# A change to a kernel

A Trainium2 kernel in raw Bass. Each change is traced through the code before it is run; then its result is given, and at the end why.

## The inputs

From the reference program:

~~~python
D_MODEL = 1024
BATCH = 1
SEQ = 512
DEPTH = 1
HEAD_DIM = 64
N_HEADS_A = 8
N_KV_A = 2
N_HEADS_B = 8
N_KV_B = 2
WIDTH_A = N_HEADS_A * HEAD_DIM
WIDTH_B = N_HEADS_B * HEAD_DIM
MIX_WIDTH = WIDTH_A + WIDTH_B
Q_BLOCK = 128
WINDOW = 128
GRID_W = 64
ROPE_THETA = 10000.0
EPS = 1e-6
D_FF = ((8 * D_MODEL + 3 * 256 - 1) // (3 * 256)) * 256
IN_COLS = (N_HEADS_A + 2 * N_KV_A + N_HEADS_B + 2 * N_KV_B) * HEAD_DIM
SPLITS = tuple(int(s) for s in np.cumsum([WIDTH_A, N_KV_A * HEAD_DIM, N_KV_A * HEAD_DIM,
                                           WIDTH_B, N_KV_B * HEAD_DIM])[:])
PLE_DIM = 256
D_POOL = D_MODEL // 2
POOL_WINDOWS = (2, 4, 8, 16)
N_POOL_GROUPS = len(POOL_WINDOWS)
POOL_GROUP_DIM = D_POOL // N_POOL_GROUPS
SB_HEADS = 8
SB_HEAD_DIM = 64
D_SB = SB_HEADS * SB_HEAD_DIM
D_FF_2 = ((8 * D_MODEL // 3 + 255) // 256) * 256
D_IN = D_POOL + 3 * D_SB + 2 * D_MODEL
RMS_EPS = 1e-6
_drawn_inputs = setup_inputs
def setup_inputs(seed=0):
    out = dict(first_inputs(seed))
    for name, value in second_inputs(seed + 1).items():
        if name != "x":
            out[name + "_2"] = value
    return out
def setup_inputs(seed=0):
    import zlib
    import numpy as np
    out = dict(_drawn_inputs(seed))
    spreads = {}
    factors = {'sink_b': 8.0,
     'norm_mix_2': 7.882,
     'pool_scale_2': 8.0,
     'norm_ffn_2': 19.236,
     'norm_ple_2': 64.0,
     'norm_final_2': 7.431,
     'p_2': 3.765,
     'w_ple_gate_2': 5.641,
     'w_ple_proj_2': 3.772}
    for name, (base, spread) in spreads.items():
        noise = np.random.default_rng([zlib.crc32(name.encode()), seed]).standard_normal(out[name].shape)
        drawn = base * np.exp(spread * noise) if base else spread * noise
        out[name] = __import__('jax').numpy.asarray(drawn.astype(out[name].dtype))
    for name, factor in factors.items():
        out[name] = (out[name] * factor).astype(out[name].dtype)
    return out
~~~

## The kernel

This version passes the check below. Parts that the changes do not touch are left out, as marked.

~~~python
D = 1024
S = 512
P = 128
KD = D // P
FF = 2816
KF = FF // P
HD = 64
NH = 8
NB = S // P
EPS = 1e-6
SCALE = HD ** -0.5
POOL_WINDOWS = (2, 4, 8, 16)
# ... lines 13 to 43 left out
G_QN = sum(GAIN_W)
G_KN = G_QN + 1
G_QROT, G_KROT = G_QN + 2, G_QN + 3
G_SINK = G_QN + 4
G_COLS = G_SINK + NH
# ... lines 49 to 51 left out
C_HONE, C_MASK = C1_AT, C1_AT + 2 * P
C_COSA, C_SINA, C_COSB, C_SINB = (C1_AT + 4 * P + S * i for i in range(4))
C_COLS = C_SINB + S
SINK_AT = 3 * P
# ... lines 56 to 67 left out
STEPS = [(0, 2 * c + n, b, 0, NB) for c in range(NH // 2) for b in range(NB) for n in range(2)] + [
    (1, 2 * c + n, b, max(b - 1, 0), min(b + 2, NB)) for c in range(NH // 2) for b in range(NB) for n in range(2)]
def build(nc, xT, x, pT, weights, gains, consts, out):
    import concourse.bass as bass
    from concourse import mybir
    from contextlib import ExitStack
# ... lines 74 to 77 left out
    ctx = ExitStack()
    with ctx:
        def sb(name, shape, dt=f32, stack=ctx):
            return stack.enter_context(nc.sbuf_tensor(name, shape, dt))
        def sem(name):
            return ctx.enter_context(nc.semaphore(name))
        sb("first_row", [P, 224])
        X = sb("X", [P, KD, S])
        with ExitStack() as landing:
            w_raw = [sb(f"w_raw{i}", [P, RAW], stack=landing) for i in range(SLOTS)]
        w_lo = [sb(f"w_lo{i}", [P, RAW], f32r) for i in range(SLOTS)]
        with ExitStack() as attention:
            sb("w_hi_first", [P, 2, RAW], stack=attention)
            PT3 = sb("PT3", [P, NB, S], stack=attention)
        w_hi = [sb(f"w_hi{i}", [P, RAW], f32r) for i in range(SLOTS)]
        with ExitStack() as late_projection:
            sb("PP_front", [P, 4, S], stack=late_projection)
            wl = sb("wl", [P, 4, 2, 2 * P], f32r, late_projection)
        PP = sb("PP", [P, KD, S])
        with ExitStack() as first_block:
            p_hi = sb("p_hi", [P, 2, S], f32r, first_block)
            p_lo = sb("p_lo", [P, 2, S], f32r, first_block)
        OB = sb("OB", [P, 4, S])
        ident = sb("ident", [P, P])
        ones = sb("ones", [P, P])
        gain = sb("gain", [P, G_COLS])
        stat = sb("stat", [P, 5, NB])
        sb("row_end", [P, 16])
        with ExitStack() as mixer:
            wq_raw = sb("wq_raw", [P, 4 * P], stack=mixer)
        with ExitStack() as mixer:
            wq_lo = sb("wq_lo", [P, 4 * P], f32r, mixer)
# ... lines 110 to 115 stand in the diff
        factors_sb = sb("factors_sb", [P, S])
        with ExitStack() as lowpart:
            h_lo = sb("h_lo", [P, KD, S], f32r, lowpart)
        F = sb("F", [P, KD, S])
        with ExitStack() as highpart:
            OT = sb("OT", [P, 8, S], stack=highpart)
        h_hi = sb("h_hi", [P, KD, S], f32r)
        with ExitStack() as st:
            with ExitStack() as st2:
                F1 = sb("F1", [P, KD, S], stack=st2)
                wp_raw = sb("wp_raw", [P, RAW], stack=st2)
                wp_hi = sb("wp_hi", [P, RAW], f32r, st2)
                wp_lo = sb("wp_lo", [P, RAW], f32r, st2)
            QA = sb("QA", [P, NH // 2, S], stack=st)
            QB = sb("QB", [P, NH // 2, S], stack=st)
            KA = sb("KA", [P, 2, S], stack=st)
            KB = sb("KB", [P, 2, S], stack=st)
            prob = sb("prob", [P, 3, S], stack=st)
            VA = sb("VA", [P, NB, P], stack=st)
            VB = sb("VB", [P, NB, P], stack=st)
            with ExitStack() as st2:
                c1 = sb("c1", [P, C_COLS - C1_AT], stack=st2)
            sb("c1_head", [P, C_COSA - C1_AT], stack=st)
            sb("c1_tables", [P, 4 * S], stack=st)
            PT = sb("PT", [P, 2, NB, S], stack=st)
            ysq = sb("ysq", [P, 2, S], stack=st)
            rt = sb("rt", [P, 5, S], stack=st)
            ident_r = sb("ident_r", [P, P], f32r, st)
            mask_r = sb("mask_r", [P, 2, P], f32r, st)
            nmax = sb("nmax", [P, 64], stack=st)
            den = sb("den", [P, 64], stack=st)
            rden = sb("rden", [P, 64], stack=st)
        with ExitStack() as st:
            mid_hi = sb("mid_hi", [P, KF, S], f32r, st)
# ... lines 150 to 155 stand in the diff
                with ExitStack() as st3:
                    E2 = sb("E2", [P, 2, 1280], stack=st3)
                with ExitStack() as st3:
                    A2 = sb("A2", [P, 2, 1280], stack=st3)
                E2_lo = sb("E2_lo", [P, 2, 1280], f32r, st2)
                E2_hi = sb("E2_hi", [P, 2, 1280], f32r, st2)
            with ExitStack() as st2:
                pl_hi = sb("pl_hi", [P, 4, S], f32r, st2)
                pl_lo = sb("pl_lo", [P, 4, S], f32r, st2)
            with ExitStack() as st2:
                m_hi = sb("m_hi", [P, KD, S], f32r, st2)
                m_lo = sb("m_lo", [P, KD, S], f32r, st2)
            sb("mixer_room", [P, 3 * 4 * S + 4 * 1280], stack=st)
            GA = sb("GA", [P, KD, S], stack=st)
            GB = sb("GB", [P, KD, S], stack=st)
# ... lines 171 to 176 stand in the diff
        ps = ctx.enter_context(nc.psum_tensor("ps", [P, 8, S], f32))
        R_BANK, SS_BANK, STEP_BANK = 4, 5, 6
        HSUM_BANK, SIDE_BANK = 6, 7
        raw_landed = [sem(f"raw_landed{i}") for i in range(SLOTS)]
        wp_landed, wp_hi_ready, wp_lo_ready, wl_lo_ready = (
            sem(n) for n in ("wp_landed", "wp_hi_ready", "wp_lo_ready", "wl_lo_ready"))
        gate_ready = sem("gate_ready")
        zeroed = sem("zeroed")
        hi_ready, lo_ready = sem("hi_ready"), sem("lo_ready")
        first_landed = [sem(f"first_landed{q}") for q in range(4)]
        first_hi, first_lo = sem("first_hi"), sem("first_lo")
        wq_landed, wq_hi_ready, wq_lo_ready = (sem(n) for n in ("wq_landed", "wq_hi_ready", "wq_lo_ready"))
        pool_done, pool_out = sem("pool_done"), sem("pool_out")
        group_done = sem("group_done")
        evac_act, evac_dve = sem("evac_act"), sem("evac_dve")
        x_landed = [sem(f"x_landed{i}") for i in range(5)]
        rows_landed = [sem(f"rows_landed{b}") for b in range(NB)]
        gain_landed, c0_landed, c1_landed, c2_landed, p_landed = (
            sem(n) for n in ("gain_landed", "c0_landed", "c1_landed", "c2_landed", "p_landed"))
        p_hi_ready, p_lo_ready = sem("p_hi_ready"), sem("p_lo_ready")
        dve_self, act_self = sem("dve_self"), sem("act_self")
        ysq_ready, hsum_done, hvar_ready, hguess_ready, hroot_ready, hwide_ready, hspread, v_ready = (
            sem(n) for n in ("ysq_ready", "hsum_done", "hvar_ready", "hguess_ready",
                             "hroot_ready", "hwide_ready", "hspread", "v_ready"))
        vtr_done, roped, keys_ready = sem("vtr_done"), sem("roped"), sem("keys_ready")
# ... lines 202 to 210 stand in the diff
        sink_ready = sem("sink_ready")
        sig_ready, merged, m_hi_ready, m_lo_ready = (sem(n) for n in ("sig_ready", "merged", "m_hi_ready", "m_lo_ready"))
        x_new = [sem(f"x_new{i}") for i in range(3)]
        silu_ready, prod_ready, prod_hi, prod_lo = (
            sem(n) for n in ("silu_ready", "prod_ready", "prod_hi_ready", "prod_lo_ready"))
        half_done, half_in, half_added = sem("half_done"), sem("half_in"), sem("half_added")
        x_scaled, last_scaled, turned = sem("x_scaled"), sem("last_scaled"), sem("turned")
        out_ready, out_act, out_stored = sem("out_ready"), sem("out_act"), sem("out_stored")
        class Count:
            def __init__(self, sem, base=0):
                self.sem, self.base = sem, base
            def __call__(self, n):
                return self.sem, self.base + n
# ... lines 224 to 235 left out
        class Norm:
            def __init__(self, n, kind, before):
# ... lines 238 to 242 left out
                tiles = [sq[:, 0, :], sq[:, 1, :], hf[:, 0, :], hf[:, 1, :]]
# ... lines 244 to 297 left out
        PT_slots = [PT[:, 0, :, :], PT[:, 1, :, :], w_raw[2][:, :].rearrange("p (k s) -> p k s", k=NB), PT3[:, :, :]]
        x_rows = PT[:, :, :, :].rearrange("p i b s -> p (i b s)")
        y_last = [sq[:, 1, :], hf[:, 0, :], hf[:, 1, :], sq[:, 0, :]]
# ... lines 301 to 309 left out
        def tr_bank(s):
            return 4 + (s + 1) % 2
        def out_bank(c):
            return 6 if c < 7 else 5
        def roped_upto(j):
            return sum(c not in V1 for c in ORDER1[:j + 1])
        HALF = S // 2
        def half_of(i):
            return slice(i * HALF, (i + 1) * HALF)
        GATE_BANKS, SUM_BANKS = (3, 6), (5, 7)
        TURNED_BANKS = ((0, 3), (1, 5), (4, 6), (2, 7))
        TURNED = [(0, 0), (1, 0), (2, 0), (3, 0), (0, 1), (1, 1), (2, 1), (3, 1)]
        def gcol(name, k):
# ... lines 323 to 328 stand in the diff
            return raw_landed[u % SLOTS], 16 * (u // SLOTS + (u % SLOTS > 0))
        def quarter(t, q):
            return t[:, q * RAW // 4:(q + 1) * RAW // 4]
        def tiles_of(u):
            if U_DOWN1 <= u < U_IN2 or U_DOWN2 <= u < U_PLEG:
                return DOWN_TILES
            return 16
        @block.sync
        def _(sp):
            def load(u):
                slot, width = u % SLOTS, tiles_of(u) * P
                if u >= SLOTS:
                    sp.wait_ge(group_done, USED[u - SLOTS])
                if u == U_OUT1 + 2:
                    sp.wait_ge(av_done, NH)
# ... lines 344 to 353 left out
            for b in range(NB):
# ... lines 355 to 359 left out
            for u in range(U_OUT1 + SLOTS, N_UNITS):
                load(u)
                if u == U_IN2 + SLOTS - 1:
                    sp.dma_start(E2[:, 0, 0:3 * P], consts[:, C_TRI:C_TRI + 3 * P]).then_inc(c2_landed, 16)
# ... lines 364 to 372 left out
            sp.wait_ge(out_stored, 16 * 2 * NB)
        @block.gpsimd
        def _(pool):
            def sum_squares(nm):
                if nm.kind == "split":
                    pool.wait_ge(*nm.before.total(1))
                    pool.wait_ge(*nm.squares(1))
                    for j in range(1, nm.pooled):
                        pool.wait_ge(*nm.squares(j + 1))
                        if j > 1:
                            pool.wait_ge(*nm.summed(j - 1))
                        nc.gpsimd.tensor_tensor(sqsum[:, :], nm.squared[0] if j == 1 else sqsum[:, :], nm.squared[j],
                                                ALU.add).then_inc(nm.summed.sem, 1)
                    return
                if nm.before is not None:
                    pool.wait_ge(*nm.before.total(1))
                nc.gpsimd.memset(sqsum[:, :], 0.0).then_inc(nm.summed.sem, 1)
                for j in range(nm.sums - 1):
                    pool.wait_ge(*nm.squares(j + 1))
# ... lines 392 to 408 stand in the diff
        def _(pe):
            def mm(out, lhsT, rhs, start=True, stop=True, loose=False):
                return nc.tensor.matmul(out, lhsT, rhs, start=start, stop=stop, skip_group_check=loose)
            def three(bank, slot, t, hi, lo, start, stop):
                whi = (wp_hi if slot is None else w_hi[slot])[:, t * P:(t + 1) * P]
                wlo = (wp_lo if slot is None else w_lo[slot])[:, t * P:(t + 1) * P]
                mm(ps[:, bank, :], whi, hi, start, False)
                mm(ps[:, bank, :], whi, lo, False, False)
                return mm(ps[:, bank, :], wlo, hi, False, stop)
            def wait_bank(phase, j):
                if BEFORE[phase, j]:
                    e, n = BEFORE[phase, j]
                    pe.wait_ge(evac_act if e == "A" else evac_dve, n)
            def group(slot, t0, ks, bank, hi, lo, start=True, stop=True, ready=None, hooks={}):
                for n, k in enumerate(ks):
                    if n in hooks:
                        hooks[n]()
                    if ready is not None:
                        pe.wait_ge(ready[0], ready[1] + k + 1)
# ... lines 428 to 430 left out
            def first_units(phase, u, units, ks, hi, lo, readies, before={}, per=2):
                for n, (k, ready) in enumerate(zip(ks, readies)):
                    if n in before:
                        before[n]()
                    pe.wait_ge(*ready)
# ... lines 436 to 456 left out
            def total(nm):
                for src, ready, n in ((sqsum[:, :], nm.summed, nm.n), (sq[:, (nm.n - 1) % 2, :], nm.squares, nm.n)):
                    pe.wait_ge(*ready(n))
                    for b in range(NB):
                        last = mm(ps[:, nm.ss_bank, b * P:(b + 1) * P], src[:, b * P:(b + 1) * P], ones[:, :],
                                  ready is nm.summed and b == 0, True, loose=True)
                last.then_inc(nm.total.sem, 1)
            def sum_part(nm, j):
# ... lines 465 to 468 left out
                src = sqsum[:, :] if j < nm.pooled else nm.squared[j]
                for b in range(NB):
                    last = mm(ps[:, nm.ss_bank, b * P:(b + 1) * P], src[:, b * P:(b + 1) * P], ones[:, :],
                              j < nm.pooled and b == 0, True, loose=True)
# ... lines 473 to 476 left out
            def wide_total(nm):
                pe.wait_ge(*nm.summed(nm.sums))
                mm(ps[:, nm.ss_bank, :], ones[:, :], sqsum[:, :]).then_inc(nm.total.sem, 1)
            def spread(out, b):
                return nc.tensor.transpose(out, stat[:, 3, b:b + 1].to_broadcast([P, P]), ident[:, :])
            def spread_heads(n):
# ... lines 483 to 489 left out
                for b in range(NB):
# ... lines 491 to 493 left out
            def factor(nm):
                pe.wait_ge(*nm.root(1))
                if nm.before is not None:
                    pe.wait_ge(*nm.before.factor_used)
                for b in range(NB):
# ... lines 499 to 501 left out
            def item(j):
                c = ORDER1[j]
                if c in V1:
# ... lines 505 to 507 left out
                    for b in range(NB):
# ... lines 509 to 512 left out
                if c in NORMED:
# ... lines 514 to 519 left out
                    at = C_HONE - C1_AT
                    for b in range(NB):
                        o = 8 * n + 2 * b
                        last = mm(ps[:, HSUM_BANK, o:o + 2], ysq[:, n % 2, b * P:(b + 1) * P], c1[:, at:at + P:HD],
                                  n == 0 and b == 0, True, loose=True)
                    last.then_inc(hsum_done, 1)
            def scores(t):
# ... lines 527 to 544 left out
                at = SINK_AT - w if kind else 0
                if kind:
                    pe.wait_ge(sink_ready, 2 * (t - 16) + 2)
                if kind:
                    for n in range(2):
                        bank = ps[:, (2 * t + n) % 4, at:at + w].rearrange("p (j c) -> p j c", c=P)
                        if k1 - k0 == 3:
                            mm(bank[:, 0:3:2, :], ident_r[:, :], mask_r[:, :, :], True, False, loose=True)
                        elif b:
                            mm(bank[:, 0, :], ident_r[:, :], mask_r[:, 0, :], True, False, loose=True)
                        else:
                            mm(bank[:, 1, :], ident_r[:, :], mask_r[:, 1, :], True, False, loose=True)
                for n in range(2):
                    r = slice(HD * n, HD * n + HD)
                    last = mm(ps[:, (2 * t + n) % 4, at:at + w], q[r, c, b * P:(b + 1) * P],
                              k[r, (c // 2 + n) % 2, k0 * P:k1 * P], kind == 0, True, loose=True)
# ... lines 561 to 563 left out
            for _ in range(WARM):
                mm(ps[:, SIDE_BANK, 0:P], zeros, zeros)
# ... lines 566 to 593 left out
            def weighted(c, n):
                if n == 0:
                    if c == NH - 1:
# ... lines 597 to 602 left out
                order = ([(kb, 0, NB) for kb in range(NB)] if 2 * c < NH else
                         [(1, 0, 3), (0, 0, 2), (2, 1, 4), (3, 2, 4)])
                kb, q0, q1 = order[n]
                for g in (2 * c, 2 * c + 1):
                    r, v, kv = HD * (g % 2), (VA if g < NH else VB), (g % NH) // 4
                    part = mm(ps[r:r + HD, out_bank(c), q0 * P:q1 * P], v[:, kb, kv * HD:(kv + 1) * HD],
                              PT_slots[g % 4][:, kb, q0 * P:q1 * P], n == 0, n == len(order) - 1, loose=True)
# ... lines 610 to 612 left out
            for s, (kind, h, b, k0, k1) in enumerate(STEPS):
# ... lines 614 to 628 left out
                for kb in range(k0, k1):
                    last = nc.tensor.transpose(ps[:, tr_bank(s), (kb - k0) * P:(kb - k0 + 1) * P],
                                               prob[:, s % 3, (kb - k0) * P:(kb - k0 + 1) * P], ident[:, :])
# ... lines 632 to 656 left out
            def ple_late(j):
                pe.wait_ge(wl_lo_ready, 1)
                wait_bank("plel", j)
                for k in range(2):
                    whi, wlo = (wl[:, j, part, k * P:(k + 1) * P] for part in range(2))
                    bank = ps[:, BANK["plel", j], :]
                    mm(bank, whi, p_hi[:, k, :], k == 0, False)
                    mm(bank, whi, p_lo[:, k, :], False, False)
                    last = mm(bank, wlo, p_hi[:, k, :], False, k == 1)
# ... lines 666 to 692 left out
            def vee(i):
# ... lines 694 to 696 left out
                for b in range(NB):
# ... lines 698 to 704 left out
            def pool_map(i, bank):
                pe.wait_ge(wq_lo_ready, 1)
                pe.wait_ge(pl_lo_ready, i + 1)
                wt = slice(i * P, (i + 1) * P)
                mm(ps[:, bank, :], wq_hi[:, wt], pl_hi[:, i, :], True, False)
                mm(ps[:, bank, :], wq_hi[:, wt], pl_lo[:, i, :], False, False)
                mm(ps[:, bank, :], wq_lo[:, wt], pl_hi[:, i, :], False, True).then_inc(pool_done, 1)
            ZAT = [0, 512, 1024, 896]
            Z2 = [ps[:, 3 * n:3 * n + 3, :].rearrange("p b s -> p (b s)") for n in range(2)]
            def both_scores(i):
                if i:
                    pe.wait_ge(a_done, 2 * i)
# ... lines 717 to 727 stand in the diff
                    pe.wait_ge(evac_dve, EVAC["in2", j - 2][1])
                elif j % 4 == 1:
                    pe.wait_ge(ob_ready, (j - 16) // 4)
                else:
                    pe.wait_ge(evac_dve, EVAC["in2", j - (2 if j % 4 == 2 else 1)][1])
                if j % 2 == 0:
                    pe.wait_ge(lo_ready, U_IN2 + j // 2)
                group((U_IN2 + j // 2) % SLOTS, j % 2 * KD, KS, BANK["in2", j], h_hi, h_lo)
            def cumulate(h):
                Z = Z2[h % 2]
# ... lines 738 to 750 stand in the diff
                pe.wait_ge(a_done, 2 * i + 2)
                pe.wait_ge(pool_out, i + 1)
                for kb in range(NB):
                    for n in range(2):
                        w, r, h = S - kb * P, slice(HD * n, HD * n + HD), 2 * i + n
                        last = mm(ps[r, 7, kb * P:S], V2[:, kb, h * HD:(h + 1) * HD],
                                  A2[:, n, ZAT[kb]:ZAT[kb] + w], kb == 0, kb == 3, loose=True)
                last.then_inc(av2_done, 1)
            pe.wait_ge(c2_ready, 2)
            for i in range(NH // 2):
                both_scores(i)
                gate_chunk(16 + 4 * i)
# ... lines 763 to 784 left out
            sqsum_all = sqsum[:, :]
            def final_part(i, src):
                for b in (2 * i, 2 * i + 1):
                    last = mm(ps[:, SUM_BANKS[i], b * P:(b + 1) * P], src[:, b * P:(b + 1) * P], ones[:, :],
                              src is sqsum_all and b == 2 * i, True, loose=True)
# ... lines 790 to 799 left out
            for i in range(2):
                bank = ps[:, GATE_BANKS[i], half_of(i)]
                for k in KS:
                    t = slice((KD + k) * P, (KD + k + 1) * P)
                    mm(bank, w_hi[slot][:, t], h_hi[:, k, half_of(i)], k == 0, False)
                    mm(bank, w_hi[slot][:, t], h_lo[:, k, half_of(i)], False, False)
                    last = mm(bank, w_lo[slot][:, t], h_hi[:, k, half_of(i)], False, k == KD - 1)
# ... lines 807 to 810 left out
            square = sq[:, 1, :]
# ... lines 812 to 815 left out
            final_part(0, sq[:, 0, :])
            final_part(1, sq[:, 0, :])
# ... lines 818 to 835 left out
        def _(act):
# ... lines 837 to 841 left out
            def af(out, in_, func, **kw):
                return nc.scalar.activation(out, in_, func, **kw)
            def split(u):
                slot, width = u % SLOTS, tiles_of(u)
                act.wait_ge(*landed(u))
                af(w_hi[slot][:, 0:width * P], w_raw[slot][:, 0:width * P], ACT.Copy).then_inc(hi_ready, 1)
# ... lines 848 to 857 left out
            def high_one(nm, dst, k, n0):
                act.wait_ge(*nm.f32(k + 1))
                af(dst[:, n0 + k, :], hf[:, k % 2, :], ACT.Copy).then_inc(nm.hi.sem, 1)
# ... lines 861 to 863 left out
            def late_part(nm, name, k):
                af(h_hi[:, k, :], X[:, k, :], ACT.Copy, scale=gcol(name, k)).then_inc(nm.hi.sem, 1)
# ... lines 866 to 875 left out
            for k in range(KD):
                if k < 2 or k % 2 == 0:
                    act.wait_ge(x_landed[k if k < 2 else k // 2 + 1], 16)
                af(h_hi[:, k, :], X[:, k, :], ACT.Copy, scale=gcol("norm_mix_pre", k)).then_inc(n_mix_pre.hi.sem, 1)
                if k % 2 == 0:
                    act.wait_ge(first_landed[k // 2], 16)
                    af(quarter(w_hi[0], k // 2), quarter(w_raw[0], k // 2), ACT.Copy).then_inc(first_hi, 1)
            split(1)
            def vee_block(j, b):
                c = ORDER1[j]
                v = af((VA if c == 5 else VB)[:, b, :], ps[:, vee_bank(j), b * P:(b + 1) * P], ACT.Copy,
                       scale=stat[:, 3, b:b + 1])
                if b == NB - 1:
                    v.then_inc(v_ready, 1)
            def finish(j):
                c = ORDER1[j]
                if c in V1:
                    act.wait_ge(vtr_done, V1.index(c) + 1)
                    act.wait_ge(*n_mix_pre.root(1))
                    for b in range(NB):
# ... lines 896 to 901 left out
            def widen(j):
# ... lines 903 to 906 left out
                af(rt[:, 2 + n % 2, :].rearrange("p (c h) -> p c h", h=HD),
                   head_stat(3, n).unsqueeze(2).to_broadcast([P, 2 * NB, HD]), ACT.Copy).then_inc(hwide_ready, 1)
            def swap_keys(j):
                c = ORDER1[j]
                if c in (4, 10):
                    k = KA if c == 4 else KB
                    act.wait_ge(roped, ROPED.index(c) + 1)
                    for i in range(2):
                        last = af(k[HD * (1 - i):HD * (2 - i), 1, :], k[HD * i:HD * i + HD, 0, :], ACT.Copy)
                    last.then_inc(keys_ready, 1)
            def row_squares(b):
# ... lines 918 to 920 left out
                if b == NB - 1:
                    row.then_inc(n_mix_pre.total.sem, 1)
            def evacuate(j):
# ... lines 924 to 932 left out
                af(y_of(j), ps[:, BANK["in1", j], :], ACT.Copy).then_inc(evac_act, 1)
            for j in range(LATE1):
# ... lines 935 to 941 left out
                if j == 2:
                    for b in range(NB):
# ... lines 944 to 952 left out
                if j == 5:
                    act.wait_ge(p_landed, 16)
                    af(p_hi[:, :, :], hf[:, :, :], ACT.Copy).then_inc(p_hi_ready, 1)
                if j == 6:
                    act.wait_ge(c0_landed, 32)
                    act.wait_ge(c1_landed, 16)
                    af(ident_r[:, :], ident[:, :], ACT.Copy).then_inc(masks_ready, 1)
                    af(mask_r[:, :, :], c1[:, C_MASK - C1_AT:C_MASK - C1_AT + 2 * P].rearrange("p (m c) -> p m c", m=2),
                       ACT.Copy).then_inc(masks_ready, 1)
            widen(LATE1 - 2)
            def copy_pt(s):
# ... lines 964 to 969 left out
                af(PT_slots[(2 * c + s % 2) % 4][:, k0:k1, b * P:(b + 1) * P],
                   ps[:, tr_bank(s), 0:n * P].rearrange("p (b c) -> p b c", b=n), ACT.Copy).then_inc(pt_ready, 1)
            def copy_out(c):
                act.wait_ge(av_done, c + 1)
                af(OT[:, c, :], ps[:, out_bank(c), :], ACT.Copy).then_inc(ot_ready, 1)
# ... lines 975 to 977 left out
            def exponential(s):
# ... lines 979 to 983 left out
                at = SINK_AT + 1 - w if kind else 0
                af(prob[:, s % 3, 0:w], ps[:, s % 4, at:at + w], ACT.Exp, bias=nmax[:, s:s + 1],
                   accum_out=den[:, s:s + 1]).then_inc(exp_done, 1)
            for s in range(len(STEPS)):
# ... lines 988 to 1007 left out
                if LATE_V <= s < LATE_V + NB:
# ... lines 1009 to 1028 left out
            af(wp_hi[:, 0:RAW // 2], wp_raw[:, 0:RAW // 2], ACT.Copy).then_inc(wp_hi_ready, 1)
            af(wl[:, :, 0, :], wp_raw[:, RAW // 2:RAW].rearrange("p (c x) -> p c x", c=4), ACT.Copy
               ).then_inc(wp_hi_ready, 1)
            for j in range(KD):
                act.wait_ge(group_done, GROUP["out1", j])
                square(n_mix_post, j, ps[:, j % 4, :])
                af(F1[:, j, :], ps[:, j % 4, :], ACT.Copy).then_inc(evac_act, 1)
# ... lines 1036 to 1038 left out
            def ple_out(phase, j):
                act.wait_ge(group_done, GROUP[phase, j])
                af(PP[:, j + 4 * (phase == "plel"), :], ps[:, BANK[phase, j], :], ACT.Copy).then_inc(evac_act, 1)
# ... lines 1042 to 1051 left out
            def ffn(phase, u_ff, mids0, nm, wide):
                for i in range(KF // 2):
                    if i or not wide:
                        split(u_ff + 2 * i + 2)
                    for c in range(2):
                        act.wait_ge(evac_dve, EVAC[phase, 4 * i + c][1])
                        af(sq[:, c, :], sq[:, c, :], ACT.Silu).then_inc(silu_ready, 1)
                    for c in range(2):
                        act.wait_ge(prod_ready, mids0 + 2 * i + 1 + c)
                        af(mid_hi[:, 2 * i + c, :], hf[:, c, :], ACT.Copy).then_inc(prod_hi, 1)
# ... lines 1062 to 1070 left out
            def down1(j):
                square(n_ffn_post, j, ps[:, j % 2, :])
                af(F[:, j, :], ps[:, j % 2, :], ACT.Copy).then_inc(evac_act, 1)
# ... lines 1074 to 1087 left out
            def finish_vee(i):
                act.wait_ge(v2tr_done, i + 1)
                af(V2[:, :, i * P:(i + 1) * P], ps[:, 4 + i % 2, :].rearrange("p (b c) -> p b c", b=NB),
                   ACT.Copy).then_inc(v2_ready, 1)
            for u in range(2, 8):
                split(U_IN2 + u + 2)
                if u == 3:
                    act.wait_ge(wq_landed, 16)
                    af(wq_hi[:, :], wq_raw[:, :], ACT.Copy).then_inc(wq_hi_ready, 1)
                if u == 2:
                    act.wait_ge(c2_landed, 32)
                    af(c2[:, 0:3 * P], E2[:, 0, 0:3 * P], ACT.Copy).then_inc(c2_ready, 1)
                    af(c2[:, 3 * P:4 * P], ident[:, :], ACT.Copy).then_inc(c2_ready, 1)
# ... lines 1101 to 1103 left out
            Z2 = [ps[:, 3 * n:3 * n + 3, :].rearrange("p b s -> p (b s)")[:, 0:1280] for n in range(2)]
            def copy_ob(c):
                act.wait_ge(av2_done, c + 1)
                af(OB[:, c, :], ps[:, 7, :], ACT.Copy).then_inc(ob_ready, 1)
            def pl_high(i):
                act.wait_ge(pooled, i + 1)
                af(pl_hi[:, i, :], UP[:, i, :], ACT.Copy).then_inc(pl_hi_ready, 1)
            def pool_scaled(i):
                act.wait_ge(pool_done, i + 1)
                af(UP[:, i, :], ps[:, 7, :], ACT.Copy, scale=gcol("pool_scale_2", i)
                   ).then_inc(pool_out, 1)
            def ya_high(i):
                act.wait_ge(pool_out, i + 1)
                act.wait_ge(group_done, GROUP["in2", 31])
                af(h_hi[:, i, :], UP[:, i, :], ACT.Copy).then_inc(ya_hi, 1)
            act.wait_ge(c2_ready, 2)
            for i in range(NH // 2):
                if i:
                    copy_ob(i - 1)
                act.wait_ge(z_done, i + 1)
                for n in range(2):
                    e = E2[:, n, :]
                    link(af(e, Z2[n], ACT.Abs))
# ... lines 1127 to 1134 stand in the diff
                af(A2[:, 0, :], Z2[0], ACT.Exp).then_inc(a_done, 1)
                act.wait_ge(cum_done, 2 * i + 2)
                af(A2[:, 1, :], Z2[1], ACT.Exp).then_inc(a_done, 1)
                pool_scaled(i)
                split(U_IN2 + 8 + 2 * i + 3)
            for i in range(4):
                ya_high(i)
            def yb_high(i):
                act.wait_ge(ob_ready, i + 1)
                act.wait_ge(group_done, GROUP["in2", 31])
                af(h_hi[:, 4 + i, :], OB[:, i, :], ACT.Copy).then_inc(yb_hi, 1)
            copy_ob(3)
            for i in range(4):
# ... lines 1148 to 1157 left out
            for j in range(KD):
                act.wait_ge(merged, j + 1)
                af(m_hi[:, j, :], GB[:, j, :], ACT.Copy).then_inc(m_hi_ready, 1)
# ... lines 1161 to 1178 left out
            def scale_x(k):
                af(XG[:, k, :], X[:, k, :], ACT.Copy, scale=gcol("norm_final_2", k)).then_inc(x_scaled, 1)
            def turned_out(b, part):
                act.wait_ge(turned, TURNED.index((b, part)) + 1)
                af(OUT[:, b, part, :], ps[:, TURNED_BANKS[b][part], :], ACT.Copy, scale=stat[:, 3, b:b + 1]
# ... lines 1184 to 1197 left out
            def half_square(i):
# ... lines 1199 to 1201 left out
                af(sq[:, 1, half_of(i)], X[:, KD - 1, half_of(i)], ACT.Square).then_inc(n_final.squares.sem, 1)
# ... lines 1203 to 1221 left out
        def _(dve):
# ... lines 1223 to 1231 left out
            def ts(out, a, s1, op0, s2=None, op1=None):
                return (nc.vector.tensor_scalar(out, a, s1, s2, op0, op1) if op1 is not None
# ... lines 1234 to 1236 left out
            def low(out, full, hi):
                return tt(out, full, hi.bitcast(f32), ALU.subtract)
            def split(u):
                slot, width = u % SLOTS, tiles_of(u)
                dve.wait_ge(hi_ready, u)
                low(w_lo[slot][:, 0:width * P], w_raw[slot][:, 0:width * P], w_hi[slot][:, 0:width * P]
                    ).then_inc(lo_ready, 1)
            def refine(out, v, r0):
                link(stt(out, v, -0.5, r0, ALU.mult, ALU.mult))
                link(tt(out, out, r0, ALU.mult))
                return stt(out, out, 1.5, r0, ALU.add, ALU.mult)
            def variance(nm, width=D):
                dve.wait_ge(*nm.total(1))
                ts(stat[:, 0, :], ps[:, nm.ss_bank, 0:S:P], 1.0 / width, ALU.mult, EPS, ALU.add
                   ).then_inc(nm.var.sem, 1)
            def wide_factors(nm):
                dve.wait_ge(*nm.total(1))
                ts(hf[:, 0, :], ps[:, nm.ss_bank, :], -0.5 / D, ALU.mult, -0.5 * EPS, ALU.add).then_inc(nm.var.sem, 1)
# ... lines 1255 to 1257 left out
                stt(factors_sb[:, :], hf[:, 0, :], 1.5, hf[:, 1, :], ALU.add, ALU.mult).then_inc(nm.f32.sem, 1)
# ... lines 1259 to 1269 left out
            def apply_low(nm, dst_hi, dst_lo, k, n0):
                dve.wait_ge(*nm.hi(k + 1))
                low(dst_lo[:, n0 + k, :], hf[:, k % 2, :], dst_hi[:, n0 + k, :]).then_inc(nm.lo.sem, 1)
# ... lines 1273 to 1282 left out
            def scaled(bank, out, scale=None):
                if scale is None:
                    return tt(out, bank, factors_sb[:, :], ALU.mult)
                return stt(out, bank, scale, factors_sb[:, :], ALU.mult, ALU.mult)
            def apply_post(nm, f, name, added, late, late_name, u_split):
                dve.wait_ge(*nm.factor(1))
                for k in range(KD + 1):
# ... lines 1290 to 1297 left out
                    if k < KD:
                        dve.wait_ge(*nm.f32(k + 1))
                        tt(X[:, k, :], X[:, k, :], step, ALU.add).then_inc(x_new[0], 1)
# ... lines 1301 to 1303 left out
            for k in range(KD):
                late_low(n_mix_pre, "norm_mix_pre", k)
                if k % 2 == 0:
                    dve.wait_ge(first_hi, k // 2 + 1)
                    low(quarter(w_lo[0], k // 2), quarter(w_raw[0], k // 2), quarter(w_hi[0], k // 2)
                        ).then_inc(first_lo, 1)
            split(1)
            def scale_tables():
                dve.wait_ge(*n_mix_pre.factor(1))
                for at in (C_COSB - C1_AT, C_SINB - C1_AT):
                    last = tt(c1[:, at:at + S], c1[:, at:at + S], ps[:, SIDE_BANK, :], ALU.mult)
# ... lines 1315 to 1329 left out
            def first_factors():
                dve.wait_ge(*n_mix_pre.total(1))
                ts(stat[:, 0, :], stat[:, 4, :], 1.0 / D, ALU.mult, EPS, ALU.add).then_inc(n_mix_pre.var.sem, 1)
# ... lines 1333 to 1336 left out
            def rope(j, ahead=False):
# ... lines 1338 to 1341 left out
                cos, sin = (at - C1_AT for at in ((C_COSA, C_SINA) if normed else (C_COSB, C_SINB)))
                at = G_KN if key else G_QN
                scale, scale_rot = ((gain[:, at:at + 1], gain[:, at + 2:at + 3]) if normed else
                                    (1.0, 1.0) if key else (SCALE, SCALE))
                before = ORDER1[j - 1] if ORDER1[j - 1] in NORMED else None
                if before is None and j > 1:
# ... lines 1348 to 1352 left out
                if normed:
                    n = NORMED.index(c)
                    dve.wait_ge(hsum_done, n + 1)
                    stt(head_stat(0, n), ps[:, HSUM_BANK, 8 * n:8 * n + 8], 1.0 / HD, eps_columns, ALU.mult, ALU.add
# ... lines 1357 to 1359 left out
                if before is not None:
                    finish_normed(j - 1)
                out = y_of(j)
                if not normed:
                    dst = KB[:, 0, :] if key else QB[:, c - 6, :]
                    tt(dst, straight, crossed, ALU.add).then_inc(roped, 1)
                    return
                link(tt(out, straight, crossed, ALU.add))
                dve.wait_ge(hguess_ready, n + 1)
                refine(head_stat(3, n), head_stat(0, n), head_stat(2, n)).then_inc(hroot_ready, 1)
            def late_rope(j, part):
# ... lines 1371 to 1381 left out
                else:
                    dve.wait_ge(dve_self, late_marks[j])
                    tt(QB[:, ORDER1[j] - 6, :], straight, crossed, ALU.add).then_inc(roped, 1)
# ... lines 1385 to 1390 left out
            for j in range(1, LATE1 - 1):
# ... lines 1392 to 1396 left out
                if j == 6:
                    dve.wait_ge(p_hi_ready, 1)
                    low(p_lo[:, :, :], hf[:, :, :], p_hi[:, :, :]).then_inc(p_lo_ready, 1)
            def negmax(s):
# ... lines 1401 to 1404 left out
                at, end = (SINK_AT - (k1 - k0) * P, SINK_AT + 1) if kind else (0, S)
                nc.vector.tensor_reduce(nmax[:, s:s + 1], ps[:, s % 4, at:end], AX.X, ALU.max,
                                        negate=True).then_inc(nmax_ready, 1)
            def normalise(s):
# ... lines 1409 to 1411 left out
                if s + 4 < 64 and STEPS[s + 4][0]:
                    at = G_SINK + STEPS[s + 4][1]
                    nc.vector.tensor_copy(ps[:, s % 4, SINK_AT:SINK_AT + 1], gain[:, at:at + 1]).then_inc(sink_ready, 1)
# ... lines 1415 to 1446 left out
            for u in range(UNITS_OUT1):
                split(U_OUT1 + u + 2)
                if u == 0:
                    dve.wait_ge(wp_hi_ready, 1)
                    low(wp_lo[:, 0:RAW // 2], wp_raw[:, 0:RAW // 2], wp_hi[:, 0:RAW // 2]).then_inc(wp_lo_ready, 1)
                    dve.wait_ge(wp_hi_ready, 2)
                    low(wl[:, :, 1, :], wp_raw[:, RAW // 2:RAW].rearrange("p (c x) -> p c x", c=4), wl[:, :, 0, :]
# ... lines 1454 to 1457 left out
            def ffn(phase, u_ff, mids0, nm, wide):
                wide_factors(nm)
                for i in range(KF // 2):
                    if i or not wide:
                        split(u_ff + 2 * i + 2)
                    for c in range(2):
# ... lines 1464 to 1466 left out
                        scaled(ps[:, BANK[phase, 4 * i + c], :], sq[:, c, :]).then_inc(evac_dve, 1)
                    for c in range(2):
# ... lines 1469 to 1474 left out
                        tt(hf[:, c, :], hf[:, c, :], sq[:, c, :], ALU.mult).then_inc(prod_ready, 1)
                    for c in range(2):
                        dve.wait_ge(prod_hi, mids0 + 2 * i + 1 + c)
                        low(mid_lo[:, 2 * i + c, :], hf[:, c, :], mid_hi[:, 2 * i + c, :]).then_inc(prod_lo, 1)
# ... lines 1479 to 1496 left out
            for u in range(2, 8):
# ... lines 1498 to 1500 left out
                if u == 3:
                    dve.wait_ge(wq_hi_ready, 1)
                    low(wq_lo[:, :], wq_raw[:, :], wq_hi[:, :]).then_inc(wq_lo_ready, 1)
            def pool_group(g):
# ... lines 1505 to 1508 left out
                while step < w:
                    dst = hf[:, n % 2, :]
                    nc.vector.tensor_copy(dst[:, 0:step], src[:, 0:step])
                    link(tt(dst[:, step:S], src[:, step:S], src[:, 0:S - step], ALU.add))
                    src, step, n = dst, 2 * step, n + 1
                tmp = hf[:, n % 2, 0:PADW]
                link(tt(tmp, src[:, 0:PADW], inv_count[:, g * PADW:(g + 1) * PADW], ALU.mult))
                tt(u[:, 0:PADW], tmp, u[:, 0:PADW], ALU.subtract)
                stt(u[:, PADW:S], src[:, PADW:S], 1.0 / w, u[:, PADW:S], ALU.mult, ALU.subtract
                    ).then_inc(pooled, 1)
            dve.wait_ge(evac_dve, EVAC["in2", 15][1])
            dve.wait_ge(v2tr_done, 4)
            dve.wait_ge(c2_landed, 32)
            Z2 = [ps[:, 3 * n:3 * n + 3, :].rearrange("p b s -> p (b s)")[:, 0:1280] for n in range(2)]
            def softplus(h):
                dve.wait_ge(ln_done, h + 1)
                e = E2[:, h % 2, :]
                stt(e, Z2[h % 2], 0.0, e, ALU.max, ALU.add).then_inc(sp_ready, 1)
# ... lines 1527 to 1532 stand in the diff
                softplus(2 * i)
                chunk2(j)
                softplus(2 * i + 1)
                softplus_low(2 * i)
                softplus_low(2 * i + 1)
                chunk2(j + 1)
                dve.wait_ge(pl_hi_ready, i + 1)
                low(pl_lo[:, i, :], UP[:, i, :], pl_hi[:, i, :]).then_inc(pl_lo_ready, 1)
                split(U_IN2 + 8 + 2 * i + 2)
                chunk2(j + 2)
                split(U_IN2 + 8 + 2 * i + 3)
                chunk2(j + 3)
            for j in range(4):
                dve.wait_ge(ya_hi, j + 1)
                low(h_lo[:, j, :], UP[:, j, :], h_hi[:, j, :]).then_inc(ya_lo, 1)
            for i in range(4):
                dve.wait_ge(yb_hi, i + 1)
                low(h_lo[:, 4 + i, :], OB[:, i, :], h_hi[:, 4 + i, :]).then_inc(yb_lo, 1)
# ... lines 1551 to 1556 left out
            for j in range(KD):
# ... lines 1558 to 1561 left out
                tt(GB[:, j, :], GB[:, j, :], GA[:, j, :], ALU.add).then_inc(merged, 1)
                dve.wait_ge(m_hi_ready, j + 1)
                low(m_lo[:, j, :], GB[:, j, :], m_hi[:, j, :]).then_inc(m_lo_ready, 1)
                if j % 4 == 3:
                    split(U_BRB + j // 4 + 2)
            for j in range(KD):
                dve.wait_ge(group_done, GROUP["out2", j])
                tt(X[:, j, :], X[:, j, :], ps[:, j % 4, :], ALU.add).then_inc(evac_dve, 1)
# ... lines 1570 to 1575 left out
            for j in range(KD):
# ... lines 1577 to 1579 left out
                tt(X[:, j, :], X[:, j, :], ps[:, j % 2, :], ALU.add).then_inc(evac_dve, 1)
# ... lines 1581 to 1589 left out
            def gate_out(j):
                dve.wait_ge(gate_ready, j + 1)
                link(tt(hf[:, j % 2, :], hf[:, j % 2, :], PP[:, j, :], ALU.mult))
                tt(X[:, j, :], X[:, j, :], hf[:, j % 2, :], ALU.add).then_inc(x_new[1], 1)
# ... lines 1594 to 1606 left out
            def half_gate_out(i):
# ... lines 1608 to 1610 left out
                tt(X[:, KD - 1, h], X[:, KD - 1, h], hf[:, 1, h], ALU.add).then_inc(half_added, 1)
            def half_variance(i):
                b = slice(2 * i, 2 * i + 2)
                dve.wait_ge(*n_final.total(i + 1))
                ts(stat[:, 0, b], ps[:, SUM_BANKS[i], 2 * i * P:2 * i * P + 2 * P:P], 1.0 / D, ALU.mult, EPS, ALU.add).then_inc(n_final.var.sem, 1)
# ... lines 1616 to 1634 left out
            tt(sq[:, 1, half_of(1)], X[:, KD - 1, half_of(1)], X[:, KD - 1, half_of(1)], ALU.mult
# ... lines 1636 to 1674 left out
def tiles(w, order=None):
    k, n = w.shape
    t = w.reshape(k // P, P, n // P, P).transpose(2, 0, 1, 3)
    return t if order is None else t[order]
# ... lines 1679 to 1682 left out
def pack_pairs(a, b):
    import numpy as np
    return np.stack([pack(tiles(a), 16), pack(tiles(b), 16)], 1).reshape(-1, P, RAW)
def kernel(**inputs):
# ... lines 1687 to 1714 left out
    cols.append(np.broadcast_to(a["sink_b"].reshape(1, NH), (P, NH)))
# ... lines 1716 to 1730 left out
~~~

## The check

Each version is built for the chip and then run in the instruction-level simulator with its race detector on. The run must end, and the outputs must be finite and agree with the reference within bounds. A version can fail by a data race, a semaphore race, a deadlock, NaN or inf, wrong values, a read of memory that it has not written, or a refusal by the build. The simulator fills memory that was never written with NaN and refuses most reads of bytes that still belong to an earlier tile. The race detector takes semaphore waits and drains, with what follows from them, as order. Queue order serves between TensorE's matmuls and transposes, except in the row-tile case below; on another engine it does not order a compute instruction's write after an earlier compute instruction's read, whatever the distance. It also counts as data races, when nothing orders them, two engines on one PSUM bank and 32-partition quadrant, reads included; two matmuls from different row tiles of one tiling mode into one bank and quadrant; and two Pool instructions in which different Q7 cores both read or both write the same 16 partitions, the cores being counted from each operand's start partition. A wait on an engine's compute instruction covers its earlier compute instructions. Most reads of SBUF or PSUM bytes last written under another tensor's name are refused, padding included.

## Change 1, to the kernel above

~~~diff
--- before.py
+++ after.py
@@ -110,6 +110,8 @@
             wq_hi = sb("wq_hi", [P, 4 * P], f32r, mixer)
         sq = sb("sq", [P, 2, S])
         hf = sb("hf", [P, 2, S])
+        with ExitStack() as stick_breaking:
+            later_hi_even = sb("later_hi_even", [P, 3 * P], f32r, stick_breaking)
         sqsum = sb("sqsum", [P, S])
         with ExitStack() as shared:
             diag = sb("diag", [P, NB, P], stack=shared)
@@ -150,6 +152,9 @@
             mid_lo = sb("mid_lo", [P, KF, S], f32r, st)
         with ExitStack() as st:
             with ExitStack() as st2:
+                with ExitStack() as st3:
+                    later_lo_odd = sb("later_lo_odd", [P, 4, S], f32r, st3)
+                    later_hi_odd = sb("later_hi_odd", [P, 4, S], f32r, st3)
                 Q2 = sb("Q2", [P, 4, S], stack=st2)
                 K2 = sb("K2", [P, 4, S], stack=st2)
                 V2 = sb("V2", [P, NB, S], stack=st2)
@@ -171,6 +176,7 @@
             UP = sb("UP", [P, 4, S], stack=st)
             inv_count = sb("inv_count", [P, 4 * PADW], stack=st)
             c2 = sb("c2", [P, 4 * P], f32r, st)
+            later_lo_even = sb("later_lo_even", [P, 3 * P], f32r, st)
         with ExitStack() as st:
             OUT = sb("OUT", [P, NB, 2, S], stack=st)
             XG = sb("XG", [P, KD, S], stack=st)
@@ -202,9 +208,11 @@
         masks_ready, s_done, nmax_ready, exp_done, pn_ready, tr_done, pt_ready, av_done, ot_ready = (
             sem(n) for n in ("masks_ready", "scores_done", "negmax_ready", "exp_done", "prob_normed", "transposed",
                              "pt_ready", "av_done", "ot_ready"))
-        z_done, ln_done, sp_ready, sp_masked, cum_done, a_done, av2_done, ob_ready = (
-            sem(n) for n in ("z_done", "ln_done", "sp_ready", "sp_masked", "cum_done", "a_done", "av2_done", "ob_ready"))
+        z_done, ln_done, sp_ready, cum_done, a_done, av2_done, ob_ready = (
+            sem(n) for n in ("z_done", "ln_done", "sp_ready", "cum_done", "a_done", "av2_done", "ob_ready"))
         c2_ready, sp_hi, sp_lo = sem("c2_ready"), sem("sp_hi"), sem("sp_lo")
+        later_part, later_ready, later_hi_ready, later_lo_ready = (
+            sem(n) for n in ("later_part", "later_ready", "later_hi_ready", "later_lo_ready"))
         v2tr_done, v2_ready = sem("v2tr_done"), sem("v2_ready")
         pooled, pl_hi_ready, pl_lo_ready = sem("pooled"), sem("pl_hi_ready"), sem("pl_lo_ready")
         ya_ready, ya_hi, ya_lo, yb_hi, yb_lo = (sem(n) for n in ("ya_ready", "ya_hi", "ya_lo", "yb_hi", "yb_lo"))
@@ -323,6 +331,11 @@
             c = GAIN_AT[name] + k
             return gain[:, c:c + 1]
         X_PARTS = [(0, 1), (1, 2), (2, 4), (4, 6), (6, 8)]
+        later = sq[:, :, 0:3 * P]
+        def later_hi(h):
+            return later_hi_even[:, :] if h % 2 == 0 else later_hi_odd[:, h // 2, 0:3 * P]
+        def later_lo(h):
+            return later_lo_even[:, :] if h % 2 == 0 else later_lo_odd[:, h // 2, 0:3 * P]
         def store(b, part):
             return out[b * P:(b + 1) * P, part * S:(part + 1) * S], OUT[:, b, part, :]
         def landed(u):
@@ -392,17 +405,20 @@
                     pool.wait_ge(*nm.summed(j + 1))
                     nc.gpsimd.tensor_tensor(sqsum[:, :], sqsum[:, :], sq[:, j % 2, :], ALU.add
                                             ).then_inc(nm.summed.sem, 1)
-            def zero_masked(t):
-                for at in (0, 512, 896, 1024):
-                    v = t[:, at:at + P]
-                    last = nc.gpsimd.affine_select(out=v, in_=v, compare_op=ALU.is_gt, fill=0.0, base=0,
-                                                   pattern=[[1, P]], channel_multiplier=-1)
-                return last
+            def later_sums(h):
+                e, t = E2[:, h % 2, :], later[:, h % 2, :]
+                pool.wait_ge(sp_ready, h + 1)
+                nc.gpsimd.tensor_tensor(t[:, 2 * P:3 * P], e[:, 1024 + P:1024 + 2 * P], e[:, 896:896 + P], ALU.add
+                                        ).then_inc(later_part, 1)
+                nc.gpsimd.tensor_tensor(t[:, 0:P], e[:, 512 + P:512 + 2 * P], e[:, 1024:1024 + P], ALU.add)
+                pool.wait_ge(later_part, h + 1)
+                nc.gpsimd.tensor_tensor(t[:, P:2 * P], e[:, 512 + 2 * P:512 + 3 * P], t[:, 2 * P:3 * P], ALU.add
+                                        ).then_inc(later_ready, 1)
             for nm in norms[1:7]:
                 sum_squares(nm)
             for h in range(NH):
-                pool.wait_ge(sp_ready, h + 1)
-                zero_masked(E2[:, h % 2, :]).then_inc(sp_masked, 1)
+                later_sums(h)
+            pool.wait_ge(cum_done, NH)
             for nm in norms[7:]:
                 sum_squares(nm)
         @block.tensor
@@ -717,11 +733,17 @@
                 else:
                     pe.wait_ge(evac_dve, EVAC["in2", 13][1])
                     pe.wait_ge(v2_ready, 4)
+                identity, mask = c2[:, 3 * P:4 * P], c2[:, 2 * P:3 * P]
+                for n in range(2):
+                    middle = ps[:, 3 * n + 1, :].rearrange("p (j c) -> p j c", c=P)
+                    mm(Z2[n][:, 0:P], identity, mask, True, False, loose=True)
+                    mm(middle[:, 0:4:3, :], identity, mask.unsqueeze(1).to_broadcast([P, 2, P]), True, False, loose=True)
+                    mm(Z2[n][:, 1024:1024 + P], identity, mask, True, False, loose=True)
                 for kb in range(NB):
                     for n in range(2):
                         w, r = S - kb * P, slice(HD * n, HD * n + HD)
                         last = mm(Z2[n][:, ZAT[kb]:ZAT[kb] + w], K2[r, i, kb * P:(kb + 1) * P], Q2[r, i, kb * P:S],
-                                  kb < 3, True, loose=True)
+                                  False, True, loose=True)
                 last.then_inc(z_done, 1)
             def gate_chunk(j):
                 if j < 18:
@@ -738,13 +760,19 @@
                 for ready, e in ((sp_hi, E2_hi[:, h % 2, :]), (sp_lo, E2_lo[:, h % 2, :])):
                     pe.wait_ge(ready, h + 1)
                     for kb in range(NB):
-                        for later in range(kb, NB):
-                            w = S - later * P
-                            o = ZAT[kb] + (later - kb) * P
-                            last = mm(Z[:, o:o + w], c2[:, 0:P] if later == kb else c2[:, P:2 * P],
-                                      e[:, ZAT[later]:ZAT[later] + w], False, True, loose=True)
-                for kb in range(NB):
-                    last = mm(Z[:, ZAT[kb]:ZAT[kb] + P], c2[:, 3 * P:4 * P], c2[:, 2 * P:3 * P], False, True,
+                        w = S - kb * P
+                        mm(Z[:, ZAT[kb]:ZAT[kb] + w], c2[:, 0:P], e[:, ZAT[kb]:ZAT[kb] + w], False, True, loose=True)
+                    for kb in range(NB - 1):
+                        o = ZAT[kb] + P
+                        mm(Z[:, o:o + P], c2[:, P:2 * P], e[:, ZAT[kb + 1]:ZAT[kb + 1] + P], False, True, loose=True)
+                    if ready is sp_hi:
+                        pe.wait_ge(later_hi_ready, h + 1)
+                        t = later_hi(h)
+                    else:
+                        pe.wait_ge(later_lo_ready, h + 1)
+                        t = later_lo(h)
+                    mm(Z[:, 2 * P:4 * P], c2[:, P:2 * P], t[:, 0:2 * P], False, True, loose=True)
+                    last = mm(Z[:, ZAT[1] + 2 * P:ZAT[1] + 3 * P], c2[:, P:2 * P], t[:, 2 * P:3 * P], False, True,
                               loose=True)
                 last.then_inc(cum_done, 1)
             def both_outputs(i):
@@ -1127,8 +1155,10 @@
                     link(af(e, e, ACT.Exp, scale=-1.0))
                     af(e, e, ACT.Ln, bias=1.0).then_inc(ln_done, 1)
                 for n in range(2):
-                    act.wait_ge(sp_masked, 2 * i + n + 1)
+                    act.wait_ge(sp_ready, 2 * i + n + 1)
                     af(E2_hi[:, n, :], E2[:, n, :], ACT.Copy).then_inc(sp_hi, 1)
+                    act.wait_ge(later_ready, 2 * i + n + 1)
+                    af(later_hi(2 * i + n), later[:, n, :], ACT.Copy).then_inc(later_hi_ready, 1)
                 pl_high(i)
                 split(U_IN2 + 8 + 2 * i + 2)
                 act.wait_ge(cum_done, 2 * i + 1)
@@ -1527,6 +1557,8 @@
             def softplus_low(h):
                 dve.wait_ge(sp_hi, h + 1)
                 low(E2_lo[:, h % 2, :], E2[:, h % 2, :], E2_hi[:, h % 2, :]).then_inc(sp_lo, 1)
+                dve.wait_ge(later_hi_ready, h + 1)
+                low(later_lo(h), later[:, h % 2, :], later_hi(h)).then_inc(later_lo_ready, 1)
             for i in range(NH // 2):
                 j = 16 + 4 * i
                 pool_group(i)
~~~

### Trace

1. Hunks in order.
   - New `later_hi_even` [P,384], in a closed stack just before `sqsum`.
   - `later_lo_odd` and `later_hi_odd`, in a closed stack just before `Q2`/`K2`.
   - `later_lo_even` [P,384], after `c2`.
   - `sp_masked` goes; `later_part`, `later_ready`, `later_hi_ready` and `later_lo_ready` come.
   - `later = sq[:, :, 0:3 * P]` plus two selectors.
   - Pool: `zero_masked` becomes `later_sums`, then a wait on `cum_done` NH.
   - `both_scores`: the mask goes into PSUM first, and scores use start False.
   - `cumulate`: fewer matmuls, on summed blocks.
   - ACT waits on `sp_ready` and copies `later` to `later_hi`.
   - DVE `softplus_low` also makes `later_lo`.

2. Mask in PSUM. `ZAT = [0, 512, 1024, 896]` with widths 512, 384, 256, 128, so the diagonal blocks sit at 0, 512, 1024 and 896. `middle[:, 0:4:3, :]` picks blocks 0 and 3 of bank 3n+1, which are columns 512 and 896. One start=True matmul falls in each bank. The Trainium skill's PSUM page says `first_mm` clears the bank's bits and that a later unflagged matmul adds where the bit is set and overwrites where it is clear. Scores therefore add on the diagonals and overwrite elsewhere. The full-row mask matmul followed by 64-row scores matches `ident_r` followed by 64-row `q` in `scores`, and heads n=0 and n=1 use different banks. `pe.wait_ge(c2_ready, 2)` precedes the loop, so the mask is written.

3. Does softplus of a masked entry give 0 without `zero_masked`? With a strongly negative value, Abs, Exp(scale −1) and Ln(1+·) give 0, and `max(z,0)` gives 0. The mask constant is not printed, but it already had to drive the final Exp to nothing.

4. Sum algebra. Block (kb, qb) needs e[later][qb] for later = kb+1..qb.
   - qb = kb+1 is the second loop, at `ZAT[kb] + P`.
   - (0,2) is e1 at 512+P plus e2 at 1024, which is `t[:, 0:P]`.
   - (1,3) is e2 at 1024+P plus e3 at 896, which is `t[:, 2P:3P]`.
   - (0,3) is e1 at 512+2P plus `t[:, 2P:3P]`, which is `t[:, P:2P]`.
   
   The destinations `Z[:, 2P:4P]` and 512+256 = 768 are right. The values agree.

5. Pool ordering. The third add reads the first add's result after `pool.wait_ge(later_part, h + 1)`. All operands start at partition 0, so each core stays on its own 16 partitions. Slot h%2 is rewritten at h+2 after `sp_ready` h+3. DVE issues that softplus after `low(later_lo(h), ...)`, which had waited on `later_hi_ready` and so on ACT's copy. Reuse of the slot is ordered.

6. E2 shares its place with A2 (two successive `st3` stacks). Exp into `A2[:, 0, :]` overwrites E2[0] after `cum_done` 2i+1. Pool's read is covered, since ACT waited on `later_ready` 2i+1. DVE's read is covered through `sp_lo`, for which PE waited.

7. `later_lo_odd[:, i, :]` lies on `Q2[:, i, :]`, and `later_hi_odd` on K2. They are written for h = 2i+1 after `sp_ready`, hence after `z_done` i+1, which follows the last reads of Q2 and K2 at that i. Slabs i+1 and above keep their names, so these reads are legal.

8. `later_hi_even` lies on the first 384 columns of `sqsum`. The earlier norms' Pool sums precede the h loop, and their PE reads come before `z_done`. `pool.wait_ge(cum_done, NH)` holds back the next write of `sqsum`. For h = 2i, ACT has waited on `cum_done` of the previous pair before rewriting. `later_lo_even` has an address of its own within its stack, and its rewrite by DVE follows `sp_hi`, after the same wait.

9. What else lies on `sq`? The printed allocation is `with ExitStack() as mixer: wq_raw = ...`, then a second `with ExitStack() as mixer:` holding `wq_lo` [P,512] and `wq_hi` [P,512] (context line `wq_hi = sb("wq_hi", [P, 4 * P], f32r, mixer)` at the inner indent). Next comes `sq = sb("sq", [P, 2, S])` at the outer indent. The stack is closed by then, so `sq` takes the freed place: `wq_lo` is `sq[:, 0, :]` and `wq_hi` is `sq[:, 1, :]`, 512 columns each. This is the same overlay idiom as `w_raw` under `w_lo`.

10. Are the wq tensors still live when `later` is written? ACT writes `wq_hi` at u == 3 and DVE writes `wq_lo` at u == 3, both before the stick-breaking loop. The reader is `pool_map(i)`: `mm(ps[:, bank, :], wq_hi[:, wt], pl_hi[:, i, :], ...)` and `wq_lo[:, wt]`, wt = i·128..(i+1)·128. It waits on `pl_lo_ready, i + 1`.

11. First trip, i=0. Pool `later_sums(0)` writes `sq[:, 0, 0:384]`, over `wq_lo` columns 0..383. `later_sums(1)` writes `sq[:, 1, 0:384]`, over `wq_hi` columns 0..383. DVE runs `softplus_low(0)` and `softplus_low(1)`, which wait on `later_hi_ready` 1 and 2 and so on `later_ready` 1 and 2. Only then does it run `low(pl_lo[:, 0, :], ...)` with `pl_lo_ready` 1. So `pool_map(0)` reads `wq_hi[:, 0:128]` and `wq_lo[:, 0:128]` strictly after both were overwritten under the name `sq`.

12. Does anything reload wq in between? The only printed writers are the two at u == 3, and nothing in the diff writes wq again. i=1 and i=2 read columns 128..383, also overwritten; i=3 reads 384..511, untouched.

13. Is it instead a race first? The Pool writes precede the PE read through `later_ready`, `later_hi_ready`, `pl_lo_ready`. They follow the wq writes, since DVE's softplus comes after its wait on `wq_hi_ready` and its own `low`. The next Pool write to the slot, h=2, needs `z_done` 2, `ln_done` and `sp_ready`. ACT reaches that pair only after `pool_scaled(0)` waited on `pool_done` 1. Everything is ordered, so the detector has nothing to report there.

14. Deadlock: in the h loop Pool waits only on `sp_ready` and itself. ACT then waits on `later_ready`, DVE on `later_hi_ready`, PE on both results, and no printed wait leads back. The net three semaphores and at most 1536 bytes per partition are small; the full space total cannot be formed, since parts are left out.

15. Weighing: the arithmetic, PSUM bits and semaphores close. The overlay of `later` on live `wq_lo`/`wq_hi` is certain on every schedule. It is met at `pool_map(0)`, a read of bytes last written under another tensor's name, which the simulator should refuse before any value is compared. Without that refusal it would be wrong values.

Verdict before the run: it reads memory that it has not written, or goes out of bounds (chance of passing: 4 in 100).

### Result

The version failed with a data race.

~~~text
RaceCondition: Single-core race (core 0)
WRITE(E2_lo) without proper synchronization with prior op READ(E2) which is Pool instruction #45, but this WRITE is only synchronized with Pool instructions through #43.
Prior Instruction I-430 :  PL TensorTensor out=[dt.float32@sq_set:[[1024, 128], [1, 128]]] in=[dt.float32@E2_set+640:[[2560, 128], [1, 128]], dt.float32@E2_set+1024:[[2560, 128], [1, 128]]] op=AluOpType.add 
Current Instruction I-9727 : DVE TensorTensor wait:S[sp_hi]>=1 out=[dt.float32r@E2_lo_set:[[2560, 128], [1, 1280]]] in=[dt.float32@E2_set:[[2560, 128], [1, 1280]], dt.float32@E2_hi_set:[[2560, 128], [1, 1280]]] op=AluOpType.subtract  update:S[sp_lo]++1
~~~

## Why change 1 failed

Another version passed the same check. Against the failing version (the hunks that bear on the fault; 5 others are left out):

~~~diff
--- before.py
+++ after.py
@@ -331,11 +333,12 @@
             c = GAIN_AT[name] + k
             return gain[:, c:c + 1]
         X_PARTS = [(0, 1), (1, 2), (2, 4), (4, 6), (6, 8)]
-        later = sq[:, :, 0:3 * P]
+        def later_sum(h):
+            return sqsum[:, 0:3 * P] if h % 2 == 0 else later_odd[:, :]
         def later_hi(h):
-            return later_hi_even[:, :] if h % 2 == 0 else later_hi_odd[:, h // 2, 0:3 * P]
+            return later_high[:, h % 2, 0:3 * P]
         def later_lo(h):
-            return later_lo_even[:, :] if h % 2 == 0 else later_lo_odd[:, h // 2, 0:3 * P]
+            return later_low_even[:, :] if h % 2 == 0 else later_low_odd[:, :]
         def store(b, part):
             return out[b * P:(b + 1) * P, part * S:(part + 1) * S], OUT[:, b, part, :]
         def landed(u):
@@ -1556,9 +1559,10 @@
                 stt(e, Z2[h % 2], 0.0, e, ALU.max, ALU.add).then_inc(sp_ready, 1)
             def softplus_low(h):
                 dve.wait_ge(sp_hi, h + 1)
+                dve.wait_ge(later_ready, h + 1)
                 low(E2_lo[:, h % 2, :], E2[:, h % 2, :], E2_hi[:, h % 2, :]).then_inc(sp_lo, 1)
                 dve.wait_ge(later_hi_ready, h + 1)
-                low(later_lo(h), later[:, h % 2, :], later_hi(h)).then_inc(later_lo_ready, 1)
+                low(later_lo(h), later_sum(h), later_hi(h)).then_inc(later_lo_ready, 1)
             for i in range(NH // 2):
                 j = 16 + 4 * i
                 pool_group(i)
~~~

`E2` and `A2` each sit in a closed `st3` stack, so `E2_lo`, declared next, takes the same bytes. `mixer_room` counts `4 * 1280`, room for two such tensors, `E2_lo` and `E2_hi`. So `low(E2_lo[:, h % 2, :], E2[:, h % 2, :], ...)` works in place and destroys `E2`.

Before the change, ACT waited on `sp_masked` before the copy that raises `sp_hi`, so `sp_hi` also implied that Pool had finished with `E2`. After it, ACT and Pool both start at `sp_ready`. At h=0 DVE holds only `sp_hi` >= 1, while Pool may still be adding `E2` blocks. I-430 reads offsets 640 (512+128) and 1024, which is the add into `t[:, 0:P]`; I-9727 is the in-place write. The wait on `later_hi_ready` would imply Pool's end, but stands one line after the write.

The rule, from the check's statement and the message: a write needs a wait covering the earlier read on another engine. `dve.wait_ge(later_ready, h + 1)` before `low` covers all three adds, so it cures the fault.

The Trainium skill's architecture page calls unsynced concurrent access a real hazard. On a chip a late Pool read would take the residual instead of the softplus; how often is not run.

The trace in hindsight. Step 6 went wrong. It noted "E2 shares its place with A2 (two successive `st3` stacks)" and stopped there. It assumed the Exp into `A2` was the only overwrite, and treated DVE's `low` as merely a read of `E2`. The next printed line, `E2_lo = sb("E2_lo", ..., f32r, st2)`, comes after both `st3` stacks close and so lands on the same bytes.

No step listed what went with the removed `act.wait_ge(sp_masked, 2 * i + n + 1)`. That line carried Pool's completion into `sp_hi`, on which `softplus_low` relies.

The second fault, `later` in `sq` over `wq_lo` and `wq_hi`, follows from the printed stacks, but `pool_map(0)` comes after the first `low`, so the race is met first; that fault was not run. The passing version lacks it: its `later_sum` uses `sqsum` and `later_odd`. Step 15 ranked it first because the earlier race was missed, and that race also makes its statement that the semaphores close false.

To carry over. When a change replaces a wait on one engine's completion by a wait on an earlier event, list every later write that relied on it through another semaphore. Include in-place writes through a tensor declared after closed stacks, as `E2_lo` is on `E2`.
